# A change to a kernel

A Trainium2 kernel in Tile. Each change is traced through the code before it is run; then its result is given, and at the end why.

## The inputs

From the reference program:

~~~python
D_MODEL = 1024
BATCH = 1
SEQ = 2048
DEPTH = 2
HEAD_DIM = 64
ATTN_WIDTH = D_MODEL
N_Q_HEADS = ATTN_WIDTH // HEAD_DIM
N_KV_HEADS = N_Q_HEADS // 4
Q_PER_KV = N_Q_HEADS // N_KV_HEADS
KV_WIDTH = N_KV_HEADS * HEAD_DIM
WINDOW = 128
ATTN_BLOCK = 128
D_INNER = D_MODEL
SSM_HEAD_DIM = 64
N_SSM_HEADS = D_INNER // SSM_HEAD_DIM
N_SSM_GROUPS = 2
SSM_HEADS_PER_GROUP = N_SSM_HEADS // N_SSM_GROUPS
D_STATE = 128
CONV_WIDTH = 4
CHUNK = 128
CONV_CH = D_INNER + 2 * N_SSM_GROUPS * D_STATE
MIX_WIDTH = ATTN_WIDTH + D_INNER
IN_SPLITS = tuple(int(s) for s in np.cumsum([ATTN_WIDTH, KV_WIDTH, KV_WIDTH, ATTN_WIDTH, D_INNER, CONV_CH]))
IN_WIDTH = IN_SPLITS[-1] + N_SSM_HEADS
DEEPNORM_ALPHA = (2.0 * DEPTH) ** 0.25
DEEPNORM_BETA = (8.0 * DEPTH) ** -0.25
LN_EPS = 1e-5
RMS_EPS = 1e-5
kernel_name = "hybrid_swa_sink_ssd_deepnorm"
_drawn_inputs = setup_inputs
def setup_inputs(seed: int = 0) -> dict:
    key = jax.random.key(seed)
    ks = jax.random.split(key, 12)
    f32 = jnp.float32
    x = jax.random.normal(ks[0], (BATCH, SEQ, D_MODEL), f32)
    w_in = jax.random.normal(ks[1], (DEPTH, D_MODEL, IN_WIDTH), f32) * D_MODEL ** -0.5
    conv_w = jax.random.normal(ks[2], (DEPTH, CONV_WIDTH, CONV_CH), f32) * CONV_WIDTH ** -0.5
    conv_b = jax.random.normal(ks[3], (DEPTH, CONV_CH), f32) * 0.02
    dt0 = jnp.exp(jax.random.uniform(ks[4], (DEPTH, N_SSM_HEADS), f32) * (jnp.log(0.1) - jnp.log(0.001)) + jnp.log(0.001))
    dt_bias = dt0 + jnp.log(-jnp.expm1(-dt0))
    a_log = jnp.log(jax.random.uniform(ks[5], (DEPTH, N_SSM_HEADS), f32, 1.0, 16.0))
    d_skip = 1.0 + 0.1 * jax.random.normal(ks[6], (DEPTH, N_SSM_HEADS), f32)
    ssm_norm_w = 1.0 + 0.02 * jax.random.normal(ks[7], (DEPTH, D_INNER), f32)
    sinks = jax.random.normal(ks[8], (DEPTH, N_Q_HEADS), f32)
    w_out = jax.random.normal(ks[9], (DEPTH, MIX_WIDTH, D_MODEL), f32) * (MIX_WIDTH ** -0.5 * DEEPNORM_BETA)
    ln_g = 1.0 + 0.02 * jax.random.normal(ks[10], (DEPTH, D_MODEL), f32)
    ln_b = 0.02 * jax.random.normal(ks[11], (DEPTH, D_MODEL), f32)
    return {"x": x, "w_in": w_in, "conv_w": conv_w, "conv_b": conv_b, "dt_bias": dt_bias,
            "a_log": a_log, "d_skip": d_skip, "ssm_norm_w": ssm_norm_w, "sinks": sinks,
            "w_out": w_out, "ln_g": ln_g, "ln_b": ln_b}
def setup_inputs(seed=0):
    import zlib
    import numpy as np
    out = dict(_drawn_inputs(seed))
    spreads = {}
    factors = {'conv_b': 5.864, 'ssm_norm_w': 8.0, 'sinks': 67.087}
    for name, (base, spread) in spreads.items():
        noise = np.random.default_rng([zlib.crc32(name.encode()), seed]).standard_normal(out[name].shape)
        drawn = base * np.exp(spread * noise) if base else spread * noise
        out[name] = __import__('jax').numpy.asarray(drawn.astype(out[name].dtype))
    for name, factor in factors.items():
        out[name] = (out[name] * factor).astype(out[name].dtype)
    return out
~~~

## The kernel

This version passes the check below.

~~~python
from contextlib import ExitStack
import numpy as np
import concourse.bass as bass
import concourse.tile as tile
from concourse import mybir
from concourse.masks import make_identity
from concourse._compat import with_exitstack
F32 = mybir.dt.float32
F32R = mybir.dt.float32r
BF16 = mybir.dt.bfloat16
U8 = mybir.dt.uint8
AF = mybir.ActivationFunctionType
ALU = mybir.AluOpType
AX = mybir.AxisListType
P = 128
D = 1024
SEQ = 2048
DEPTH = 2
CH = 512
NCH = SEQ // CH
NB = CH // P
KT = D // P
ALPHA = (2.0 * DEPTH) ** 0.25
EPS = 1e-5
NEG = -1.0e30
WP = 512
GB = 1
@with_exitstack
def trunk(ctx, tc, a):
    nc = tc.nc
    PS = bass.MemoryType.PSUM
    const = ctx.enter_context(tc.tile_pool(name="const", bufs=1))
    lay = ctx.enter_context(tc.tile_pool(name="lay", bufs=2))
    xp = ctx.enter_context(tc.tile_pool(name="xp", bufs=1))
    wp = ctx.enter_context(tc.tile_pool(name="wp", bufs=3))
    ap_ = ctx.enter_context(tc.tile_pool(name="attn", bufs=2))
    sp = ctx.enter_context(tc.tile_pool(name="ssm", bufs=1))
    tp = ctx.enter_context(tc.tile_pool(name="tmp", bufs=2))
    sm = ctx.enter_context(tc.tile_pool(name="small", bufs=2))
    dram = ctx.enter_context(tc.tile_pool(name="dram", bufs=1, space=bass.MemoryType.DRAM))
    ps_acc = ctx.enter_context(tc.tile_pool(name="ps_acc", bufs=4, space=PS))
    ps_cm = ctx.enter_context(tc.tile_pool(name="ps_cm", bufs=2, space=PS))
    ps_mx = ctx.enter_context(tc.tile_pool(name="ps_mx", bufs=2, space=PS))
    def bank(pool, name):
        return pool.tile([P, 512], F32, name=name, tag="bank")
    h_dram = [dram.tile([CH, D], F32, name=f"h{c}") for c in range(NCH)]
    def w_load(src, n):
        t = wp.tile([P, WP], F32, name="wr")
        t = t[:, 0:n]
        nc.sync.dma_start(out=t if len(src.shape) == 2 else t.rearrange("p (k n) -> p k n", k=src.shape[1]), in_=src)
        return t
    ident = const.tile([P, P], F32, name="ident")
    make_identity(nc, ident)
    triu = const.tile([P, P], F32, name="triu")
    nc.sync.dma_start(out=triu, in_=a["triu"])
    triq = const.tile([P, P], F32, name="triq")
    nc.vector.tensor_scalar(out=triq, in0=triu, scalar1=0.25, scalar2=None, op0=ALU.mult)
    ones = const.tile([P, P], F32, name="ones")
    nc.vector.memset(ones, 1.0)
    low = const.tile([P, P], U8, name="low")
    nc.vector.tensor_copy(out=low, in_=w_load(a["low"], P))
    dh = const.tile([P, 16], F32, name="dh")
    nc.sync.dma_start(out=dh, in_=a["dh"])
    selc = const.tile([P, NB, P], F32R, name="selc")
    selc_f = w_load(a["selc"], 512)
    nc.vector.tensor_copy(out=selc, in_=selc_f.rearrange("p (c l) -> p c l", c=NB))
    zero = wp.tile([P, WP], F32, name="wr")[:, 0:192]
    nc.vector.memset(zero, 0.0)
    mhalf = const.tile([P, NB], F32, name="mhalf")
    nc.vector.memset(mhalf, -0.5)
    vw = []
    for i in range(3):
        pair = []
        for s in "hl":
            t = const.tile([P, 192], F32R, name=f"vw{s}{i}")
            nc.vector.tensor_copy(out=t, in_=zero)
            pair.append(t)
        vw.append(pair)
    kcar = [const.tile([P, 2, P], F32R, name=f"kc{i}") for i in range(4)]
    state = [const.tile([P, 512], F32, name=f"st{i}") for i in range(2)]
    halo = const.tile([P, 12, 3], F32, name="halo")
    cnt = {"w": 0, "vw": 0}
    def split(dst_h, dst_l, src, eng):
        if eng == "act":
            nc.scalar.copy(out=dst_h, in_=src)
        elif eng == "pool":
            nc.gpsimd.tensor_copy(out=dst_h, in_=src)
        else:
            nc.vector.tensor_copy(out=dst_h, in_=src)
        nc.vector.tensor_tensor(out=dst_l, in0=src, in1=dst_h.bitcast(F32), op=ALU.subtract)
    def w_split(dsrc, n, scale=None):
        src = w_load(dsrc, n)
        h = wp.tile([P, WP], F32R, name="wh")
        l = wp.tile([P, WP], F32R, name="wl")
        hs, ls = h[:, 0:n], l[:, 0:n]
        if scale is None:
            cnt["w"] += 1
            split(hs, ls, src, "act")
        else:
            nc.scalar.activation(out=hs, in_=src, func=AF.Copy, scale=scale)
            nc.vector.scalar_tensor_tensor(out=ls, in0=src, scalar=scale, in1=hs.bitcast(F32),
                                           op0=ALU.mult, op1=ALU.subtract)
        return hs, ls
    def layer_consts(L):
        c = {}
        t = lay.tile([P, 64], F32, name="rows")
        nc.sync.dma_start(out=t, in_=a["rows"][L])
        c["dtb"] = t[:, 0:16]
        c["aexp"] = lay.tile([P, 16], F32, name="aexp")
        nc.scalar.activation(out=c["aexp"], in_=t[:, 16:32], func=AF.Exp)
        c["dsk"] = lay.tile([P, 16], F32, name="dsk")
        nc.vector.tensor_scalar(out=c["dsk"], in0=t[:, 32:48], scalar1=0.5, scalar2=None, op0=ALU.mult)
        c["nsink"] = lay.tile([P, 16], F32, name="nsink")
        nc.vector.tensor_scalar(out=c["nsink"], in0=t[:, 48:64], scalar1=-1.0, scalar2=None, op0=ALU.mult)
        c["conv"] = lay.tile([P, 12, 5], F32, name="conv")
        nc.sync.dma_start(out=c["conv"], in_=a["conv"][L])
        c["nw"] = lay.tile([P, 8], F32, name="nw")
        nc.sync.dma_start(out=c["nw"], in_=a["nw"][L])
        return c
    def x_tiles():
        xh = [xp.tile([P, 4, CH], F32R, name=f"xh{i}") for i in range(2)]
        xl = [xp.tile([P, 4, CH], F32R, name=f"xl{i}") for i in range(2)]
        return xh, xl
    def stage_x(L, c):
        xh, xl = x_tiles()
        if L == 0:
            for k in range(KT):
                src = w_load(a["xT"][c][:, k, :], CH)
                split(xh[k // 4][:, k % 4, :], xl[k // 4][:, k % 4, :], src, "act")
        else:
            for b in range(NB):
                for kk in range(2):
                    r = w_load(h_dram[c][b * P:(b + 1) * P, kk * 512:(kk + 1) * 512], 512)
                    ps = bank(ps_mx, "ps_xt")
                    for k in range(4):
                        o = k * P
                        nc.tensor.transpose(out=ps[:, k * P:(k + 1) * P], in_=r[:, o:o + P], identity=ident)
                    pv = ps.rearrange("p (k t) -> p k t", k=4)
                    split(xh[kk][:, :, b * P:(b + 1) * P], xl[kk][:, :, b * P:(b + 1) * P], pv, "act")
        X = [(xh[k // 4][:, k % 4, :], xl[k // 4][:, k % 4, :]) for k in range(KT)]
        racc = []
        for b in range(NB):
            r = xp.tile([P, D], F32, name=f"racc{b}")
            src = a["xtok"][c * CH + b * P:c * CH + (b + 1) * P, :] if L == 0 else h_dram[c][b * P:(b + 1) * P, :]
            nc.sync.dma_start(out=r, in_=src)
            racc.append(r)
        return X, racc
    def proj_cm(X, wsrc, ps):
        for half in range(2):
            wh, wl = w_split(wsrc[:, half * 4:half * 4 + 4, :], 512)
            for kk in range(4):
                k = half * 4 + kk
                xh, xl = X[k]
                s = slice(kk * P, (kk + 1) * P)
                nc.tensor.matmul(out=ps, lhsT=wh[:, s], rhs=xh, start=(k == 0), stop=False)
                nc.tensor.matmul(out=ps, lhsT=wh[:, s], rhs=xl, start=False, stop=False)
                nc.tensor.matmul(out=ps, lhsT=wl[:, s], rhs=xh, start=False, stop=(k == KT - 1))
    def proj_tok(X, banks, k, wh, wl):
        for b in range(NB):
            xh, xl = X[k]
            s = slice(b * P, (b + 1) * P)
            nc.tensor.matmul(out=banks[b], lhsT=xh[:, s], rhs=wh, start=(k == 0), stop=False)
            nc.tensor.matmul(out=banks[b], lhsT=xh[:, s], rhs=wl, start=False, stop=False)
            nc.tensor.matmul(out=banks[b], lhsT=xl[:, s], rhs=wh, start=False, stop=(k == KT - 1))
    def stage_vdt(L, lc, X):
        banks = [bank(ps_acc, "ps_v") for _ in range(NB)]
        for k in range(KT):
            wh, wl = w_split(a["wvdt"][L][:, k, :], 272)
            proj_tok(X, [t[:, 0:272] for t in banks], k, wh, wl)
        vr = []
        dtr = sm.tile([P, NB, 16], F32, name="dtr", bufs=1)
        for b in range(NB):
            nc.vector.tensor_tensor(out=dtr[:, b, :], in0=banks[b][:, 256:272], in1=lc["dtb"], op=ALU.add)
            v = ap_.tile([P, 256], F32, name="vr", bufs=5)
            nc.scalar.copy(out=v, in_=banks[b][:, 0:256])
            vr.append(v)
        x = dtr.rearrange("p b h -> p (b h)")
        def t64(name):
            return sm.tile([P, 64], F32, name=name, bufs=1 if name[:2] in ("sp", "dt") and name not in ("dte", "dth") else 2)
        e, s, s2, q = t64("sp_e"), t64("sp_s"), t64("sp_s2"), t64("sp_q")
        nc.scalar.activation(out=e, in_=x, func=AF.Abs)
        nc.scalar.activation(out=e, in_=e, func=AF.Exp, scale=-1.0)
        nc.vector.tensor_scalar(out=s, in0=e, scalar1=2.0, scalar2=None, op0=ALU.add)
        nc.vector.reciprocal(out=s, in_=s)
        nc.vector.tensor_tensor(out=s, in0=s, in1=e, op=ALU.mult)
        nc.vector.tensor_tensor(out=s2, in0=s, in1=s, op=ALU.mult)
        nc.vector.tensor_scalar(out=q, in0=s2, scalar1=1.0 / 15, scalar2=None, op0=ALU.mult)
        for n in (13, 11, 9, 7, 5, 3):
            nc.vector.scalar_tensor_tensor(out=q, in0=q, scalar=1.0 / n, in1=s2, op0=ALU.add, op1=ALU.mult)
        nc.vector.scalar_tensor_tensor(out=q, in0=q, scalar=1.0, in1=s, op0=ALU.add, op1=ALU.mult)
        nc.vector.tensor_scalar(out=s, in0=x, scalar1=0.0, scalar2=None, op0=ALU.max)
        dt = t64("dt")
        nc.vector.scalar_tensor_tensor(out=dt, in0=q, scalar=2.0, in1=s, op0=ALU.mult, op1=ALU.add)
        da = sm.tile([P, 2, NB, 16], F32, name="da", bufs=1)
        nc.vector.scalar_tensor_tensor(out=da[:, 0], in0=dt.rearrange("p (b h) -> p b h", b=NB), scalar=-1.0,
                                       in1=lc["aexp"].unsqueeze(1).broadcast_to([P, NB, 16]),
                                       op0=ALU.mult, op1=ALU.mult)
        nc.vector.tensor_copy(out=da[:, 1], in_=da[:, 0])
        daf = da.rearrange("p u b h -> p (u b h)")
        ps = bank(ps_mx, "ps_da")
        nc.tensor.matmul(out=ps[:, 0:64], lhsT=triu, rhs=daf[:, 0:64], start=True, stop=True)
        nc.tensor.matmul(out=ps[:, 64:128], lhsT=ones, rhs=daf[:, 0:64], start=True, stop=True)
        nc.tensor.matmul(out=ps[:, 128:256], lhsT=daf, rhs=triu, start=True, stop=True)
        d = {}
        d["nacs"] = t64("nacs")
        nc.vector.tensor_scalar(out=d["nacs"], in0=ps[:, 0:64], scalar1=-1.0, scalar2=None, op0=ALU.mult)
        d["expA"] = t64("expA")
        nc.scalar.activation(out=d["expA"], in_=ps[:, 0:64], func=AF.Exp)
        nc.vector.tensor_scalar(out=d["expA"], in0=d["expA"], scalar1=0.5, scalar2=None, op0=ALU.mult)
        d["cdec"] = t64("cdec")
        nc.scalar.activation(out=d["cdec"], in_=ps[:, 64:128], func=AF.Exp)
        d["dte"] = t64("dte")
        nc.vector.tensor_tensor(out=d["dte"], in0=ps[:, 64:128], in1=d["nacs"], op=ALU.add)
        nc.scalar.activation(out=d["dte"], in_=d["dte"], func=AF.Exp)
        nc.vector.scalar_tensor_tensor(out=d["dte"], in0=d["dte"], scalar=0.25, in1=dt, op0=ALU.mult, op1=ALU.mult)
        d["dth"] = t64("dth")
        nc.vector.tensor_scalar(out=d["dth"], in0=dt, scalar1=0.5, scalar2=None, op0=ALU.mult)
        at = sm.tile([P, P], F32R, name="acsT")
        nc.vector.tensor_copy(out=at, in_=ps[:, 128:256])
        nc.vector.tensor_tensor(out=at[64:128], in0=ps[64:128, 128:256], in1=at.bitcast(F32)[64:128], op=ALU.subtract)
        d["acsT"] = at
        return vr, d
    def stage_k(L, c, pr, X):
        ps = bank(ps_cm, "ps_k")
        proj_cm(X, a["wcm"][L, pr], ps)
        kts = []
        for i in range(2):
            kv = 2 * pr + i
            kt = ap_.tile([P, 2, P + CH], F32R, name="kt", bufs=2)
            kf = kt.bitcast(F32)
            s, o = (slice(0, 64), slice(64, 128)) if i == 0 else (slice(64, 128), slice(0, 64))
            if c > 0:
                nc.gpsimd.tensor_copy(out=kt[:, :, 0:P], in_=kcar[kv].bitcast(F32))
            nc.scalar.copy(out=kt[s, 0, P:], in_=ps[s])
            nc.vector.tensor_tensor(out=kt[s, 1, P:], in0=ps[s], in1=kf[s, 0, P:], op=ALU.subtract)
            nc.scalar.copy(out=kt[o, 0, P:], in_=ps[s])
            nc.vector.tensor_copy(out=kt[o, 1, P:], in_=kf[s, 1, P:])
            nc.gpsimd.tensor_copy(out=kcar[kv], in_=kf[:, :, CH:CH + P])
            kts.append(kt)
        return kts
    def silu2(ps, name, pool, tag, bufs):
        th = tp.tile([P, 512], F32, name="th", bufs=1)
        nc.scalar.activation(out=th, in_=ps, func=AF.Tanh, scale=0.5)
        z = pool.tile([P, 512], F32, name=name, tag=tag, bufs=bufs)
        nc.vector.scalar_tensor_tensor(out=z, in0=th, scalar=1.0, in1=ps, op0=ALU.add, op1=ALU.mult)
        return z
    def proj_a(L, kv, X):
        qs, zs = [], []
        for j in range(2):
            ps = bank(ps_cm, "ps_q")
            proj_cm(X, a["wcm"][L, 2 + kv * 2 + j], ps)
            q = ap_.tile([P, 2, CH], F32R, name="q", bufs=3)
            qf = q.bitcast(F32)
            u, v = slice(0, 64), slice(64, 128)
            nc.scalar.activation(out=q[u, 0], in_=ps[u], func=AF.Copy, scale=0.125)
            nc.scalar.activation(out=q[v, 1], in_=ps[v], func=AF.Copy, scale=0.125)
            nc.vector.scalar_tensor_tensor(out=q[v, 0], in0=ps[u], scalar=0.125, in1=qf[u, 0],
                                           op0=ALU.mult, op1=ALU.subtract)
            nc.vector.scalar_tensor_tensor(out=q[u, 1], in0=ps[v], scalar=0.125, in1=qf[v, 1],
                                           op0=ALU.mult, op1=ALU.subtract)
            qs.append(q)
        for j in range(2):
            ps = bank(ps_cm, "ps_z")
            proj_cm(X, a["wcm"][L, 10 + kv * 2 + j], ps)
            zs.append(silu2(ps, "zsa", ap_, "zsa", 3))
        return qs, zs
    def v_window(v, kv):
        w = vw[cnt["vw"] % 3]
        cnt["vw"] += 1
        s = v[:, kv * 64:(kv + 1) * 64]
        nc.gpsimd.tensor_copy(out=w[0][:, 64:128], in_=s)
        nc.gpsimd.tensor_tensor(out=w[1][:, 64:128], in0=s, in1=w[0].bitcast(F32)[:, 64:128], op=ALU.subtract)
        return w
    def mix_a(L, lc, c, kv, vr, vprev, kt, qs, zs, mixt):
        bias = ap_.tile([P, 4, P], F32, name="bias", bufs=1)
        nc.sync.dma_start(out=bias, in_=a["bias"][kv])
        ns = lc["nsink"][:, kv * 4:kv * 4 + 4]
        wprev = v_window(vprev, kv) if c > 0 else None
        for b in range(NB):
            first = c == 0 and b == 0
            s4 = tp.tile([P, 4, P], F32, name="e4", bufs=3)
            if first:
                nc.gpsimd.memset(s4, NEG)
            blk = slice(b * P, (b + 1) * P)
            for j in range(2):
                ps = bank(ps_mx, "ps_s").rearrange("p (h u k) -> p h u k", h=2, u=2)
                for i in range(2):
                    if first:
                        ko, ks = ps[:, i, 1, :], slice(P, 2 * P)
                    else:
                        ko, ks = ps[:, i].rearrange("p u k -> p (u k)"), slice(b * P, b * P + 2 * P)
                    nc.tensor.matmul(out=ko, lhsT=qs[j][:, i, blk], rhs=kt[:, 0, ks], start=True, stop=False)
                    nc.tensor.matmul(out=ko, lhsT=qs[j][:, i, blk], rhs=kt[:, 1, ks], start=False, stop=True)
                sj = s4[:, 2 * j:2 * j + 2, :]
                if not first:
                    nc.scalar.copy(out=sj, in_=ps[:, :, 0, :])
                nc.vector.copy_predicated(out=sj, mask=low.unsqueeze(1).broadcast_to([P, 2, P]), data=ps[:, :, 1, :])
            m = sm.tile([P, 4], F32, name="m")
            for h in range(4):
                nc.vector.tensor_tensor_reduce(out=s4[:, h, :], in0=s4[:, h, :], in1=bias[:, h, :], scale=1.0,
                                               scalar=-3.0e38, op0=ALU.add, op1=ALU.max, accum_out=m[:, h:h + 1])
            nm = sm.tile([P, 4], F32, name="nm")
            nc.vector.scalar_tensor_tensor(out=nm, in0=m, scalar=-1.0, in1=ns, op0=ALU.mult, op1=ALU.min)
            es = sm.tile([P, 4], F32, name="es")
            nc.vector.tensor_tensor(out=es, in0=nm, in1=ns, op=ALU.subtract)
            nc.scalar.activation(out=es, in_=es, func=AF.Exp)
            den = sm.tile([P, 4], F32, name="den")
            for h in range(4):
                nc.scalar.activation(out=s4[:, h, :], in_=s4[:, h, :], func=AF.Exp, bias=nm[:, h:h + 1],
                                     accum_out=den[:, h:h + 1])
            nc.vector.tensor_tensor(out=den, in0=den, in1=es, op=ALU.add)
            nc.vector.reciprocal(out=den, in_=den)
            nc.vector.scalar_tensor_tensor(out=s4, in0=s4, scalar=0.5, in1=den.unsqueeze(2).broadcast_to([P, 4, P]),
                                           op0=ALU.mult, op1=ALU.mult)
            pt = bank(ps_mx, "ps_pt")
            for h in range(4):
                nc.tensor.transpose(out=pt[:, h * P:(h + 1) * P], in_=s4[:, h, :], identity=ident)
            ph = tp.tile([P, 4, P], F32R, name="fh")
            pl = tp.tile([P, 4, P], F32R, name="fl")
            split(ph, pl, pt.rearrange("p (h q) -> p h q", h=4), "act")
            wcur = v_window(vr[b], kv)
            terms = []
            if not first:
                gh = tp.tile([P, 4, P], F32R, name="gh", bufs=GB)
                gl = tp.tile([P, 4, P], F32R, name="gl", bufs=GB)
                for o, i in ((gh, ph), (gl, pl)):
                    nc.gpsimd.affine_select(out=o, in_=i.bitcast(F32), pattern=[[0, 4], [-1, P]],
                                            compare_op=ALU.is_ge, fill=0.0, base=-1, channel_multiplier=1)
                for i in (ph, pl):
                    nc.gpsimd.affine_select(out=i, in_=i.bitcast(F32), pattern=[[0, 4], [1, P]],
                                            compare_op=ALU.is_ge, fill=0.0, base=0, channel_multiplier=-1)
                terms += [(wprev[0], gh), (wprev[1], gh), (wprev[0], gl)]
            terms += [(wcur[0], ph), (wcur[1], ph), (wcur[0], pl)]
            po = bank(ps_mx, "ps_o")[:, 0:256].rearrange("p (j q) -> p j q", j=2)
            n = 0
            for w, pp in terms:
                for i in range(2):
                    nc.tensor.matmul(out=po, lhsT=w[:, 64 - 64 * i:192 - 64 * i],
                                     rhs=pp[:, i::2, :], start=(n == 0), stop=(n == 2 * len(terms) - 1))
                    n += 1
            t = tp.tile([P, 2, P], F32, name="yy")
            for j in range(2):
                nc.vector.tensor_tensor(out=t[:, j, :], in0=po[:, j, :], in1=zs[j][:, blk], op=ALU.mult)
            e0 = (kv % 2) * 2
            nc.scalar.copy(out=mixt[b][:, 0, e0:e0 + 2, :], in_=t)
            nc.vector.tensor_tensor(out=mixt[b][:, 1, e0:e0 + 2, :], in0=t,
                                    in1=mixt[b].bitcast(F32)[:, 0, e0:e0 + 2, :], op=ALU.subtract)
            wprev = wcur
    def new_mixt():
        return [xp.tile([P, 2, 4, P], F32R, name="mixt", bufs=4) for _ in range(NB)]
    def out_proj(L, grp, mixt, racc, evac, nw=None):
        for dh in range(2):
            banks = [bank(ps_acc, "ps_out") for _ in range(NB)]
            for e in range(4):
                wh, wl = w_split(a["wo"][L, grp, dh][:, e, :], 512, None if nw is None else nw[:, e:e + 1])
                for b in range(NB):
                    mh, ml = mixt[b][:, 0, e, :], mixt[b][:, 1, e, :]
                    nc.tensor.matmul(out=banks[b], lhsT=mh, rhs=wh, start=(e == 0), stop=False)
                    nc.tensor.matmul(out=banks[b], lhsT=mh, rhs=wl, start=False, stop=False)
                    nc.tensor.matmul(out=banks[b], lhsT=ml, rhs=wh, start=False, stop=(e == 3))
            for b in range(NB):
                evac(b, racc[b][:, dh * 512:(dh + 1) * 512], banks[b])
    def proj_s(L, lc, c, g, X, d):
        o = {}
        cl = {}
        xs_tok = sp.tile([P, NB, 512], F32, name="xs_tok")
        bt = [sp.tile([P, NB, P], F32R, name=f"bt{s}") for s in "hl"]
        for i in (4, 5, 0, 1, 2, 3):
            ti = g * 6 + i
            ps = bank(ps_cm, "ps_xbc")
            proj_cm(X, a["wcm"][L, 18 + ti], ps)
            raw = sp.tile([P, CH + 3], F32, name="craw", bufs=2)
            if c == 0:
                nc.gpsimd.memset(raw[:, 0:3], 0.0)
            else:
                nc.gpsimd.tensor_copy(out=raw[:, 0:3], in_=halo[:, ti, :])
            nc.scalar.copy(out=raw[:, 3:], in_=ps)
            nc.gpsimd.tensor_copy(out=halo[:, ti, :], in_=raw[:, CH:CH + 3])
            cw = lc["conv"][:, ti, :]
            acc = sp.tile([P, CH], F32, name="cacc", bufs=2)
            nc.scalar.activation(out=acc, in_=ps, func=AF.Identity, scale=cw[:, 3:4], bias=cw[:, 4:5])
            for j in range(3):
                nc.vector.scalar_tensor_tensor(out=acc, in0=raw[:, j:j + CH], scalar=cw[:, j:j + 1], in1=acc,
                                               op0=ALU.mult, op1=ALU.add)
            th = tp.tile([P, 512], F32, name="th", bufs=1)
            nc.scalar.activation(out=th, in_=acc, func=AF.Tanh, scale=0.5)
            nc.vector.scalar_tensor_tensor(out=acc, in0=th, scalar=1.0, in1=acc, op0=ALU.add, op1=ALU.mult)
            cl[i] = acc
            if i != 5:
                pt = bank(ps_mx, "ps_xt2")
                for b in range(NB):
                    nc.tensor.transpose(out=pt[:, b * P:(b + 1) * P], in_=acc[:, b * P:(b + 1) * P], identity=ident)
                pv = pt.rearrange("p (b n) -> p b n", b=NB)
                if i == 4:
                    split(bt[0], bt[1], pv, "act")
                else:
                    nc.scalar.copy(out=xs_tok[:, :, i * P:(i + 1) * P], in_=pv)
            else:
                ch_, cl_ = [sp.tile([P, CH], F32R, name=f"ct{s}") for s in "hl"]
                split(ch_, cl_, acc, "act")
                pc = bank(ps_mx, "ps_cb")
                for b in range(NB):
                    s = slice(b * P, (b + 1) * P)
                    nc.tensor.matmul(out=pc[:, s], lhsT=cl[4][:, s], rhs=acc[:, s], start=True, stop=True)
                cbm = sp.tile([P, NB, P], F32, name="cbm")
                nc.vector.tensor_tensor(out=cbm, in0=pc.rearrange("p (b l) -> p b l", b=NB),
                                        in1=triq.unsqueeze(1).broadcast_to([P, NB, P]), op=ALU.mult)
                o["cbm"] = cbm
                o["ct"] = (ch_, cl_)
        o["bt"] = bt
        o["xs"] = xs_tok
        banks = [bank(ps_acc, "ps_zs") for _ in range(NB)]
        for k in range(KT):
            wh, wl = w_split(a["wz"][L, g][:, k, :], 512)
            proj_tok(X, banks, k, wh, wl)
        o["zs"] = [silu2(banks[b], "zss", sp, "zss", 4) for b in range(NB)]
        return o
    def mix_s(L, lc, c, g, d, o, mixt):
        sel = [sp.tile([P, 4, P], F32R, name=f"sel{u}") for u in range(2)]
        for u in range(2):
            h0 = g * 8 + u * 4
            nc.gpsimd.tensor_tensor(out=sel[u], in0=d["acsT"].bitcast(F32).unsqueeze(1).broadcast_to([P, 4, P]),
                                    in1=dh[:, h0:h0 + 4].unsqueeze(2).broadcast_to([P, 4, P]), op=ALU.mult)
        ssq = sm.tile([P, NB], F32, name="ssq")
        for b in range(NB):
            blk = slice(b * P, (b + 1) * P)
            hs = slice(b * 16 + g * 8, b * 16 + g * 8 + 8)
            first = c == 0 and b == 0
            last = c == NCH - 1 and b == NB - 1
            xs = o["xs"][:, b, :].rearrange("p (h q) -> p h q", h=8)
            def bc(t):
                return t.unsqueeze(2).broadcast_to([P, 8, 64])
            xdt = tp.tile([P, 8, 64], F32, name="xx")
            nc.gpsimd.tensor_tensor(out=xdt, in0=xs, in1=bc(d["dth"][:, hs]), op=ALU.mult)
            yd = None
            es = []
            for u in range(2):
                pe = bank(ps_mx, "ps_e")
                nc.tensor.matmul(out=pe, lhsT=selc[:, b, :], rhs=sel[u], start=True, stop=True)
                e4 = tp.tile([P, 4, P], F32, name="e4", bufs=3)
                for h in range(4):
                    q = b * 16 + g * 8 + u * 4 + h
                    nc.vector.tensor_scalar(out=e4[:, h, :], in0=pe[:, h * P:(h + 1) * P],
                                            scalar1=d["nacs"][:, q:q + 1], scalar2=0.0, op0=ALU.add, op1=ALU.min)
                nc.scalar.activation(out=e4, in_=e4, func=AF.Exp)
                eng = nc.vector if u == 0 else nc.gpsimd
                eng.tensor_tensor(out=e4, in0=e4, in1=o["cbm"][:, b, :].unsqueeze(1).broadcast_to([P, 4, P]),
                                  op=ALU.mult)
                es.append(e4)
            yd = bank(ps_mx, "ps_yd")
            for h in range(8):
                nc.tensor.matmul(out=yd[:, h * 64:(h + 1) * 64], lhsT=es[h // 4][:, h % 4, :], rhs=xdt[:, h, :],
                                 start=True, stop=True)
            y = tp.tile([P, 512], F32, name="yy", bufs=2)
            yv = y.rearrange("p (h q) -> p h q", h=8)
            nc.gpsimd.tensor_tensor(out=yv, in0=xs, in1=bc(lc["dsk"][:, g * 8:g * 8 + 8]), op=ALU.mult)
            nc.vector.tensor_tensor(out=y, in0=y, in1=yd, op=ALU.add)
            if not first:
                sh = tp.tile([P, 512], F32R, name="gh", bufs=GB)
                sl = tp.tile([P, 512], F32R, name="gl", bufs=GB)
                split(sh, sl, state[g], "act")
                yo = bank(ps_mx, "ps_yo")
                ch_, cl_ = o["ct"]
                nc.tensor.matmul(out=yo, lhsT=ch_[:, blk], rhs=sh, start=True, stop=False)
                nc.tensor.matmul(out=yo, lhsT=ch_[:, blk], rhs=sl, start=False, stop=False)
                nc.tensor.matmul(out=yo, lhsT=cl_[:, blk], rhs=sh, start=False, stop=True)
                t1 = tp.tile([P, 8, 64], F32, name="xx")
                nc.vector.tensor_tensor(out=t1, in0=yo.rearrange("p (h q) -> p h q", h=8), in1=bc(d["expA"][:, hs]),
                                        op=ALU.mult)
                nc.gpsimd.tensor_tensor(out=yv, in0=yv, in1=t1, op=ALU.add)
            if not last:
                xd = tp.tile([P, 8, 64], F32, name="xx")
                nc.gpsimd.tensor_tensor(out=xd, in0=xs, in1=bc(d["dte"][:, hs]), op=ALU.mult)
                xh = tp.tile([P, 512], F32R, name="fh")
                xl = tp.tile([P, 512], F32R, name="fl")
                split(xh, xl, xd.rearrange("p h q -> p (h q)"), "act")
                stp = bank(ps_mx, "ps_st")
                bh, bl = o["bt"]
                nc.tensor.matmul(out=stp, lhsT=bh[:, b, :], rhs=xh, start=True, stop=False)
                nc.tensor.matmul(out=stp, lhsT=bh[:, b, :], rhs=xl, start=False, stop=False)
                nc.tensor.matmul(out=stp, lhsT=bl[:, b, :], rhs=xh, start=False, stop=True)
                sv = state[g].rearrange("p (h q) -> p h q", h=8)
                if first:
                    nc.vector.tensor_copy(out=state[g], in_=stp)
                else:
                    nc.gpsimd.tensor_tensor(out=sv, in0=sv, in1=bc(d["cdec"][:, hs]), op=ALU.mult)
                    nc.vector.tensor_tensor(out=state[g], in0=state[g], in1=stp, op=ALU.add)
            nc.gpsimd.tensor_tensor(out=y, in0=y, in1=o["zs"][b], op=ALU.mult)
            junk = tp.tile([P, 512], F32, name="th", bufs=1)
            nc.scalar.activation(out=junk, in_=y, func=AF.Square, accum_out=ssq[:, b:b + 1])
            pg = bank(ps_mx, "ps_g")
            for e in range(4):
                nc.tensor.transpose(out=pg[:, e * P:(e + 1) * P], in_=y[:, e * P:(e + 1) * P], identity=ident)
            split(mixt[b][:, 0], mixt[b][:, 1], pg.rearrange("p (e t) -> p e t", e=4), "act")
        rstd = sm.tile([P, NB], F32, name="rstd")
        nc.vector.tensor_scalar(out=rstd, in0=ssq, scalar1=1.0 / 2048, scalar2=EPS, op0=ALU.mult, op1=ALU.add)
        nc.gpsimd.tensor_tensor(out=rstd, in0=rstd, in1=mhalf, op=ALU.pow)
        nc.vector.tensor_scalar(out=rstd, in0=rstd, scalar1=0.5, scalar2=None, op0=ALU.mult)
        return rstd
    def norm_store(L, c, racc):
        for b in range(NB):
            r = racc[b]
            st = sm.tile([P, 2, 6], F32, name="bst")
            for i in range(2):
                nc.vector.bn_stats(out=st[:, i, :], in_=r[:, i * 512:(i + 1) * 512])
            mv = sm.tile([P, 2], F32, name="bmv")
            nc.vector.bn_aggr(out=mv, in_=st)
            rs = sm.tile([P, 1], F32, name="brs")
            nc.vector.tensor_scalar(out=rs, in0=mv[:, 1:2], scalar1=EPS, scalar2=None, op0=ALU.add)
            nc.gpsimd.tensor_tensor(out=rs, in0=rs, in1=mhalf[:, 0:1], op=ALU.pow)
            nc.vector.tensor_scalar(out=r, in0=r, scalar1=mv[:, 0:1], scalar2=rs, op0=ALU.subtract, op1=ALU.mult)
        for i in range(2):
            cs = slice(i * 512, (i + 1) * 512)
            gt = w_load(a["lng"][L][:, cs], 512)
            bt = w_load(a["lnb"][L][:, cs], 512)
            for b in range(NB):
                r = racc[b][:, cs]
                nc.gpsimd.tensor_tensor(out=r, in0=r, in1=gt, op=ALU.mult)
                nc.gpsimd.tensor_tensor(out=r, in0=r, in1=bt, op=ALU.add)
                if L == DEPTH - 1:
                    dst = a["out"][c * CH + b * P:c * CH + (b + 1) * P, cs]
                else:
                    dst = h_dram[c][b * P:(b + 1) * P, cs]
                nc.sync.dma_start(out=dst, in_=r)
    for L in range(DEPTH):
        lc = layer_consts(L)
        vprev = None
        for c in range(NCH):
            X, racc = stage_x(L, c)
            vr, d = stage_vdt(L, lc, X)
            for half in range(2):
                kts = stage_k(L, c, half, X)
                mixt = new_mixt()
                for i in range(2):
                    kv = half * 2 + i
                    qs, zs = proj_a(L, kv, X)
                    mix_a(L, lc, c, kv, vr, vprev, kts[i], qs, zs, mixt)
                def ev_a(b, r, ps, half=half):
                    if half == 0:
                        nc.vector.scalar_tensor_tensor(out=r, in0=r, scalar=ALPHA, in1=ps, op0=ALU.mult, op1=ALU.add)
                    else:
                        nc.vector.tensor_tensor(out=r, in0=r, in1=ps, op=ALU.add)
                out_proj(L, half, mixt, racc, ev_a)
                o = proj_s(L, lc, c, half, X, d)
                mixt = new_mixt()
                rstd = mix_s(L, lc, c, half, d, o, mixt)
                def ev_s(b, r, ps, rstd=rstd):
                    nc.vector.scalar_tensor_tensor(out=r, in0=ps, scalar=rstd[:, b:b + 1], in1=r,
                                                   op0=ALU.mult, op1=ALU.add)
                out_proj(L, 2 + half, mixt, racc, ev_s, lc["nw"][:, half * 4:half * 4 + 4])
            vprev = vr[NB - 1]
            norm_store(L, c, racc)
def _layout(x, w_in, conv_w, conv_b, dt_bias, a_log, d_skip, ssm_norm_w, sinks, w_out, ln_g, ln_b):
    f = np.float32
    x = np.asarray(x, f)[0]
    w_in = np.asarray(w_in, f)
    w_out = np.asarray(w_out, f)
    A = {}
    A["xT"] = x.T.reshape(KT, P, NCH, CH).transpose(2, 1, 0, 3)
    A["xtok"] = x
    cols = [1024 + 128 * i for i in range(2)] + [128 * i for i in range(8)] + [1536 + 128 * i for i in range(8)]
    for g in range(2):
        cols += [3584 + g * 512 + 128 * i for i in range(4)] + [4608 + g * 128, 4864 + g * 128]
    wk = w_in.reshape(DEPTH, KT, P, -1).transpose(0, 2, 1, 3)
    A["wcm"] = np.stack([wk[:, :, :, s:s + P] for s in cols], 1)
    A["wvdt"] = np.concatenate([wk[..., 1280:1536], wk[..., 5120:5136]], -1)
    A["wz"] = np.stack([wk[..., 2560 + g * 512:3072 + g * 512] for g in range(2)], 1)
    A["wo"] = w_out.reshape(DEPTH, 4, 4, P, 2, 512).transpose(0, 1, 4, 3, 2, 5)
    rows = np.concatenate([np.asarray(t, f) for t in (dt_bias, a_log, d_skip, sinks)], 1)
    A["rows"] = np.broadcast_to(rows[:, None, :], (DEPTH, P, 64))
    cv = np.concatenate([np.asarray(conv_w, f), np.asarray(conv_b, f)[:, None, :]], 1)
    order = []
    for g in range(2):
        order += [g * 512 + 128 * i for i in range(4)] + [1024 + g * 128, 1280 + g * 128]
    A["conv"] = np.stack([cv[:, :, s:s + P] for s in order], 1).transpose(0, 3, 1, 2)
    A["nw"] = np.asarray(ssm_norm_w, f).reshape(DEPTH, 8, P).transpose(0, 2, 1)
    A["lng"] = np.broadcast_to(np.asarray(ln_g, f)[:, None, :], (DEPTH, P, D))
    A["lnb"] = np.broadcast_to(np.asarray(ln_b, f)[:, None, :], (DEPTH, P, D))
    slopes = np.exp2(-8.0 * np.arange(1, 17, dtype=f) / 16).astype(f)
    i = np.arange(P)
    dist = ((i[:, None] - i[None, :]) % P).astype(f)
    A["bias"] = (-(slopes.reshape(4, 1, 4, 1) * dist[None, :, None, :])).astype(f)
    A["triu"] = (i[:, None] <= i[None, :]).astype(f)
    A["low"] = (i[None, :] <= i[:, None]).astype(f)
    r = np.arange(P)
    A["dh"] = (r[:, None] % 16 == np.arange(16)[None, :]).astype(f)
    A["selc"] = np.repeat(((r[:, None] % 64) // 16 == np.arange(4)[None, :]).astype(f), P, axis=1)
    return {k: np.ascontiguousarray(v) for k, v in A.items()}
def kernel(**inputs):
    import concourse.bacc as bacc
    from concourse.bass_utils import run_bass_kernel_spmd
    nc = bacc.Bacc("TRN2", target_bir_lowering=False, num_devices=1)
    arrays = _layout(**inputs)
    a = {n: nc.dram_tensor(n, v.shape, mybir.dt.from_np(v.dtype), kind="ExternalInput").ap()
         for n, v in arrays.items()}
    a["out"] = nc.dram_tensor("out", (SEQ, D), F32, kind="ExternalOutput").ap()
    with tile.TileContext(nc) as tc:
        trunk(tc, a)
    r = run_bass_kernel_spmd(nc, [arrays], core_ids=[0])
    return r.results[0]["out"].reshape(1, SEQ, D)
~~~

## The check

Each version is built for the chip and then run in the instruction-level simulator with its race detector on. The run must end, and the outputs must be finite and agree with the reference within bounds. A version can fail by a data race, a semaphore race, a deadlock, NaN or inf, wrong values, a read of memory that it has not written, or a refusal by the build. The simulator fills memory that was never written with NaN and refuses most reads of bytes that still belong to an earlier tile. Tile gives a tile its slot at its first write; tiles of one tag take their slots in the order in which the code first writes them, while other ready work may be reordered; a deadlock over slots is found when the kernel is built. The race detector takes semaphore waits and drains, with what follows from them, as order. Queue order serves between TensorE's matmuls and transposes, except in the row-tile case below; on another engine it does not order a compute instruction's write after an earlier compute instruction's read, whatever the distance. It also counts as data races, when nothing orders them, two engines on one PSUM bank and 32-partition quadrant, reads included; two matmuls from different row tiles of one tiling mode into one bank and quadrant; and two Pool instructions in which different Q7 cores both read or both write the same 16 partitions, the cores being counted from each operand's start partition. A wait on an engine's compute instruction covers its earlier compute instructions. Most reads of SBUF or PSUM bytes last written under another tensor's name are refused, padding included.

## Change 1, to the kernel above

~~~diff
--- before.py
+++ after.py
@@ -24,7 +24,14 @@
 EPS = 1e-5
 NEG = -1.0e30
 WP = 512
+TCKW = {'schedule_with_timeline_sim': True}
 GB = 1
+LAG = 2
+NS = 1
+TAG = {"ps_s": "s", "ps_e": "s", "ps_da": "s", "ps_pt": "t", "ps_yd": "t", "ps_st": "t", "ps_o": "o", "ps_yo": "o",
+       "ps_g": "o"}
+CB = 4
+PJ = 5
 @with_exitstack
 def trunk(ctx, tc, a):
     nc = tc.nc
@@ -38,11 +45,14 @@
     tp = ctx.enter_context(tc.tile_pool(name="tmp", bufs=2))
     sm = ctx.enter_context(tc.tile_pool(name="small", bufs=2))
     dram = ctx.enter_context(tc.tile_pool(name="dram", bufs=1, space=bass.MemoryType.DRAM))
-    ps_acc = ctx.enter_context(tc.tile_pool(name="ps_acc", bufs=4, space=PS))
-    ps_cm = ctx.enter_context(tc.tile_pool(name="ps_cm", bufs=2, space=PS))
-    ps_mx = ctx.enter_context(tc.tile_pool(name="ps_mx", bufs=2, space=PS))
+    ps_pj = ctx.enter_context(tc.tile_pool(name="ps_pj", bufs=PJ, space=PS))
+    ps_mx = ctx.enter_context(tc.tile_pool(name="ps_mx", bufs=1, space=PS))
+    ps_acc = ps_cm = ps_pj
     def bank(pool, name):
-        return pool.tile([P, 512], F32, name=name, tag="bank")
+        if pool is ps_pj:
+            return pool.tile([P, 512], F32, name=name, tag="bank")
+        tag = TAG[name]
+        return pool.tile([P, 512], F32, name=name, tag=tag, bufs=NS if tag == "s" else 1)
     h_dram = [dram.tile([CH, D], F32, name=f"h{c}") for c in range(NCH)]
     def w_load(src, n):
         t = wp.tile([P, WP], F32, name="wr")
@@ -131,20 +141,22 @@
             for b in range(NB):
                 for kk in range(2):
                     r = w_load(h_dram[c][b * P:(b + 1) * P, kk * 512:(kk + 1) * 512], 512)
-                    ps = bank(ps_mx, "ps_xt")
+                    ps = bank(ps_pj, "ps_xt")
                     for k in range(4):
                         o = k * P
                         nc.tensor.transpose(out=ps[:, k * P:(k + 1) * P], in_=r[:, o:o + P], identity=ident)
                     pv = ps.rearrange("p (k t) -> p k t", k=4)
                     split(xh[kk][:, :, b * P:(b + 1) * P], xl[kk][:, :, b * P:(b + 1) * P], pv, "act")
         X = [(xh[k // 4][:, k % 4, :], xl[k // 4][:, k % 4, :]) for k in range(KT)]
+        return X
+    def load_res(L, c):
         racc = []
         for b in range(NB):
             r = xp.tile([P, D], F32, name=f"racc{b}")
             src = a["xtok"][c * CH + b * P:c * CH + (b + 1) * P, :] if L == 0 else h_dram[c][b * P:(b + 1) * P, :]
             nc.sync.dma_start(out=r, in_=src)
             racc.append(r)
-        return X, racc
+        return racc
     def proj_cm(X, wsrc, ps):
         for half in range(2):
             wh, wl = w_split(wsrc[:, half * 4:half * 4 + 4, :], 512)
@@ -365,29 +377,10 @@
         cl = {}
         xs_tok = sp.tile([P, NB, 512], F32, name="xs_tok")
         bt = [sp.tile([P, NB, P], F32R, name=f"bt{s}") for s in "hl"]
-        for i in (4, 5, 0, 1, 2, 3):
-            ti = g * 6 + i
-            ps = bank(ps_cm, "ps_xbc")
-            proj_cm(X, a["wcm"][L, 18 + ti], ps)
-            raw = sp.tile([P, CH + 3], F32, name="craw", bufs=2)
-            if c == 0:
-                nc.gpsimd.memset(raw[:, 0:3], 0.0)
-            else:
-                nc.gpsimd.tensor_copy(out=raw[:, 0:3], in_=halo[:, ti, :])
-            nc.scalar.copy(out=raw[:, 3:], in_=ps)
-            nc.gpsimd.tensor_copy(out=halo[:, ti, :], in_=raw[:, CH:CH + 3])
-            cw = lc["conv"][:, ti, :]
-            acc = sp.tile([P, CH], F32, name="cacc", bufs=2)
-            nc.scalar.activation(out=acc, in_=ps, func=AF.Identity, scale=cw[:, 3:4], bias=cw[:, 4:5])
-            for j in range(3):
-                nc.vector.scalar_tensor_tensor(out=acc, in0=raw[:, j:j + CH], scalar=cw[:, j:j + 1], in1=acc,
-                                               op0=ALU.mult, op1=ALU.add)
-            th = tp.tile([P, 512], F32, name="th", bufs=1)
-            nc.scalar.activation(out=th, in_=acc, func=AF.Tanh, scale=0.5)
-            nc.vector.scalar_tensor_tensor(out=acc, in0=th, scalar=1.0, in1=acc, op0=ALU.add, op1=ALU.mult)
-            cl[i] = acc
+        todo = []
+        def post(i, acc):
             if i != 5:
-                pt = bank(ps_mx, "ps_xt2")
+                pt = bank(ps_pj, "ps_xt2")
                 for b in range(NB):
                     nc.tensor.transpose(out=pt[:, b * P:(b + 1) * P], in_=acc[:, b * P:(b + 1) * P], identity=ident)
                 pv = pt.rearrange("p (b n) -> p b n", b=NB)
@@ -398,7 +391,7 @@
             else:
                 ch_, cl_ = [sp.tile([P, CH], F32R, name=f"ct{s}") for s in "hl"]
                 split(ch_, cl_, acc, "act")
-                pc = bank(ps_mx, "ps_cb")
+                pc = bank(ps_pj, "ps_cb")
                 for b in range(NB):
                     s = slice(b * P, (b + 1) * P)
                     nc.tensor.matmul(out=pc[:, s], lhsT=cl[4][:, s], rhs=acc[:, s], start=True, stop=True)
@@ -407,10 +400,35 @@
                                         in1=triq.unsqueeze(1).broadcast_to([P, NB, P]), op=ALU.mult)
                 o["cbm"] = cbm
                 o["ct"] = (ch_, cl_)
+        for i in (4, 5, 0, 1, 2, 3):
+            ti = g * 6 + i
+            ps = bank(ps_cm, "ps_xbc")
+            proj_cm(X, a["wcm"][L, 18 + ti], ps)
+            cw = lc["conv"][:, ti, :]
+            acc = sp.tile([P, CH], F32, name="cacc", bufs=CB)
+            nc.scalar.activation(out=acc, in_=ps, func=AF.Identity, scale=cw[:, 3:4], bias=cw[:, 4:5])
+            for j in range(2, -1, -1):
+                m = 3 - j
+                nc.vector.scalar_tensor_tensor(out=acc[:, m:], in0=ps[:, 0:CH - m], scalar=cw[:, j:j + 1],
+                                               in1=acc[:, m:], op0=ALU.mult, op1=ALU.add)
+                if c > 0:
+                    nc.vector.scalar_tensor_tensor(out=acc[:, 0:m], in0=halo[:, ti, j:3], scalar=cw[:, j:j + 1],
+                                                   in1=acc[:, 0:m], op0=ALU.mult, op1=ALU.add)
+            nc.scalar.copy(out=halo[:, ti, :], in_=ps[:, CH - 3:CH])
+            th = tp.tile([P, 512], F32, name="th", bufs=1)
+            nc.scalar.activation(out=th, in_=acc, func=AF.Tanh, scale=0.5)
+            nc.vector.scalar_tensor_tensor(out=acc, in0=th, scalar=1.0, in1=acc, op0=ALU.add, op1=ALU.mult)
+            cl[i] = acc
+            todo.append((i, acc))
+            if len(todo) > LAG:
+                post(*todo.pop(0))
         o["bt"] = bt
         o["xs"] = xs_tok
         banks = [bank(ps_acc, "ps_zs") for _ in range(NB)]
         for k in range(KT):
+            if k == 4:
+                while todo:
+                    post(*todo.pop(0))
             wh, wl = w_split(a["wz"][L, g][:, k, :], 512)
             proj_tok(X, banks, k, wh, wl)
         o["zs"] = [silu2(banks[b], "zss", sp, "zss", 4) for b in range(NB)]
@@ -522,34 +540,46 @@
                 else:
                     dst = h_dram[c][b * P:(b + 1) * P, cs]
                 nc.sync.dma_start(out=dst, in_=r)
+    def ev_alpha(b, r, ps):
+        nc.vector.scalar_tensor_tensor(out=r, in0=r, scalar=ALPHA, in1=ps, op0=ALU.mult, op1=ALU.add)
+    def ev_add(b, r, ps):
+        nc.vector.tensor_tensor(out=r, in0=r, in1=ps, op=ALU.add)
+    def ev_rstd(rstd):
+        def ev(b, r, ps):
+            nc.vector.scalar_tensor_tensor(out=r, in0=ps, scalar=rstd[:, b:b + 1], in1=r, op0=ALU.mult, op1=ALU.add)
+        return ev
+    late = []
+    def flush():
+        while late:
+            late.pop(0)()
     for L in range(DEPTH):
         lc = layer_consts(L)
         vprev = None
         for c in range(NCH):
-            X, racc = stage_x(L, c)
+            X = stage_x(L, c)
             vr, d = stage_vdt(L, lc, X)
             for half in range(2):
                 kts = stage_k(L, c, half, X)
+                qs, zs = proj_a(L, half * 2, X)
+                flush()
+                if half == 0:
+                    racc = load_res(L, c)
                 mixt = new_mixt()
-                for i in range(2):
-                    kv = half * 2 + i
-                    qs, zs = proj_a(L, kv, X)
-                    mix_a(L, lc, c, kv, vr, vprev, kts[i], qs, zs, mixt)
-                def ev_a(b, r, ps, half=half):
-                    if half == 0:
-                        nc.vector.scalar_tensor_tensor(out=r, in0=r, scalar=ALPHA, in1=ps, op0=ALU.mult, op1=ALU.add)
-                    else:
-                        nc.vector.tensor_tensor(out=r, in0=r, in1=ps, op=ALU.add)
-                out_proj(L, half, mixt, racc, ev_a)
+                mix_a(L, lc, c, half * 2, vr, vprev, kts[0], qs, zs, mixt)
+                qs, zs = proj_a(L, half * 2 + 1, X)
+                mix_a(L, lc, c, half * 2 + 1, vr, vprev, kts[1], qs, zs, mixt)
                 o = proj_s(L, lc, c, half, X, d)
+                out_proj(L, half, mixt, racc, ev_alpha if half == 0 else ev_add)
                 mixt = new_mixt()
                 rstd = mix_s(L, lc, c, half, d, o, mixt)
-                def ev_s(b, r, ps, rstd=rstd):
-                    nc.vector.scalar_tensor_tensor(out=r, in0=ps, scalar=rstd[:, b:b + 1], in1=r,
-                                                   op0=ALU.mult, op1=ALU.add)
-                out_proj(L, 2 + half, mixt, racc, ev_s, lc["nw"][:, half * 4:half * 4 + 4])
+                def tail(L=L, c=c, half=half, mixt=mixt, racc=racc, rstd=rstd, lc=lc):
+                    out_proj(L, 2 + half, mixt, racc, ev_rstd(rstd), lc["nw"][:, half * 4:half * 4 + 4])
+                    if half == 1:
+                        norm_store(L, c, racc)
+                late.append(tail)
             vprev = vr[NB - 1]
-            norm_store(L, c, racc)
+        if L == DEPTH - 1:
+            flush()
 def _layout(x, w_in, conv_w, conv_b, dt_bias, a_log, d_skip, ssm_norm_w, sinks, w_out, ln_g, ln_b):
     f = np.float32
     x = np.asarray(x, f)[0]
@@ -594,7 +624,7 @@
     a = {n: nc.dram_tensor(n, v.shape, mybir.dt.from_np(v.dtype), kind="ExternalInput").ap()
          for n, v in arrays.items()}
     a["out"] = nc.dram_tensor("out", (SEQ, D), F32, kind="ExternalOutput").ap()
-    with tile.TileContext(nc) as tc:
+    with tile.TileContext(nc, **TCKW) as tc:
         trunk(tc, a)
     r = run_bass_kernel_spmd(nc, [arrays], core_ids=[0])
     return r.results[0]["out"].reshape(1, SEQ, D)
~~~

### Trace

1. The diff, hunk by hunk.
- Constants: `TCKW`, `LAG = 2`, `NS = 1`, `TAG`, `CB = 4`, `PJ = 5`.
- PSUM pools: `ps_pj` (tag "bank", 5 slots) replaces `ps_acc` and `ps_cm`; `ps_mx` has tags s, t, o with one slot each.
- `stage_x`: `ps_xt` moves to `ps_pj`; the residual load becomes `load_res`.
- `proj_s`: `craw` is removed; the convolution reads `ps` and `halo` directly; transposes and `ps_cb` move into `post`, deferred by `todo`; `cacc` gets 4 slots.
- Main loop: first attention `proj_a` before `flush()`; attention `out_proj` after `proj_s`; SSM `out_proj` and `norm_store` deferred into `late`.
- `TileContext` gets `schedule_with_timeline_sim`.

2. PSUM space and names. 5 + 1 + 1 + 1 = 8 banks, the number per partition. The names still taken from `ps_mx` are ps_da, ps_s, ps_pt, ps_o, ps_e, ps_yd, ps_yo, ps_st, ps_g; all nine are keys of `TAG`.

3. One slot per `ps_mx` tag: is a tile's last reader waiting on a later tile of its tag?
- Tag s: `ps_s` j=0 is released by the copy and `copy_predicated` into `s4` before j=1. `ps_e` u=0 is released by four `tensor_scalar` ops into `e4` (3 slots). `ps_da` is read only inside `stage_vdt`.
- Tag t: `ps_yd` is read by `y + yd`, which needs only a `yy` slot; `ps_st` follows and is read by the state update.
- Tag o: `ps_yo` is read into `t1`; `ps_g` is read by `split(mixt[b]...)`, and the next block's `ps_yo` waits for that. The mixt slot is checked in step 6.
No reader here depends on its successor.

4. Tag "bank" in `proj_s`. Order i = 4, 5, 0, 1, 2, 3. `post` fires when `todo` holds 3: post(4) after i=0, post(5) after i=1, post(0) after i=2, post(1) after i=3; 2 and 3 remain until `k == 4`. There the four `ps_zs` banks are mid-accumulation, leaving 5 − 4 = 1 slot. post(2) takes it, `nc.scalar.copy(out=xs_tok...)` frees it, post(3) reuses it. That copy needs `xs_tok`, first written at post(0) and last read, in its previous life, by the earlier `mix_s`. The fifth slot is what lets this finish. Each `pt` is its own tile in its own bank, so its transposes clear no written-bits of the `ps_zs` groups.

5. `cacc` with 4 slots. First writes: acc4, acc5, acc0, acc1 fill the four. post(5) reads `cl[4]` and acc5 right after the i=1 trip. acc2 then needs a slot, and both acc4 and acc5 have their last readers earlier in code. With `LAG = 2`, acc4 lives until acc1 is written: four live, exactly `CB`. SBUF: `cacc` grows by 2 × 2048 bytes, `craw` gives back 2 × 2060 or more padded, so the total does not rise.

6. `mixt` with 4 slots, each `new_mixt()` takes all four. Per half: A (attention) is written in `mix_a`, read by `out_proj(L, half, ...)` after `proj_s`; S is written in `mix_s` after that; S is read by `tail`, run at the next `flush()`, which stands before the next `mix_a`. So each set's last reader precedes the next set's first write. Between A's writes and its `out_proj` sits `proj_s`, which touches no `mixt`. Between S and `tail` sit `stage_x`, `stage_vdt`, `stage_k`, `proj_a`. Do those wait on something `tail` holds?
- `xh`/`xl` (1 slot): last read in `proj_s` of the previous half 1, earlier.
- `kt` (2), `q` (3), `zsa` (3): earlier sets are consumed by earlier `mix_a`. The second `proj_a` finds the first pair's readers already written.
- `vr` (5): `vprev` plus four new.
- `dte`, `dth`, `nacs`, `acsT` (2 slots): `tail` reads none.
- `rstd` (2 slots): one pending at a time.
- `lc["nw"]`: `lay` has 2 slots and two layers, and `tail` binds `lc=lc`.
No cycle appears.

7. `racc` (1 slot per name). At half 0, `flush()` runs the previous chunk's tail with `norm_store` and its stores, and only then `racc = load_res(L, c)`. Order of updates for a chunk: `ev_alpha` (attention 0), at half 1 `flush()` adds SSM 0, `ev_add` adds attention 1, the next flush adds SSM 1, then the norm. ALPHA is applied first and once; the sum equals the old one. `tail` binds `racc`, `mixt`, `rstd`, `L`, `c`, `half` as defaults.

8. `h_dram` across the layer edge. `stage_x(1, 0)` reads `h_dram[0]`, written at the flush in (0, 1). The tail of (0, 3) runs in (1, 0) half 0 and writes `h_dram[3]`, which is first read in (1, 3). Layer 1 stores go to `a["out"]`, and `if L == DEPTH - 1: flush()` emits the last tail.

9. Convolution values. The old code had raw[t+3] = ps[t], so tap j reads raw[t+j] = ps[t−m] with m = 3 − j. New: `acc[:, m:]` takes `ps[:, 0:CH - m]`, matching. For t < m, raw[t+j] = halo[t+j], indices j..2, which is `halo[:, ti, j:3]`, length m. For j=0, m=3: acc[0:3] uses halo[0:3]; j=2, m=1: acc[0:1] uses halo[2:3]. At c = 0 the term is skipped, equal to the removed memset, also in layer 1. Is `halo` written before being read? `nc.scalar.copy(out=halo[:, ti, :], in_=ps[:, CH - 3:CH])` runs at every c, after that trip's reads, and c=1 reads what c=0 wrote for the same ti.

10. Operand legality. The new `scalar_tensor_tensor` has one PSUM tensor input, which the Trainium skill, "PSUM — Partial Sum Buffer", gives as VectorE's limit. The halo form has SBUF inputs and pointer scalar all starting at partition 0. Offsets are whole fp32 elements. GpSimd no longer touches this path.

11. Two engines on the `ps_xbc` bank. Earlier only ScalarE read it. Now ScalarE's Identity reads it, VectorE reads it three times, then ScalarE copies the halo. The same page counts reader against reader on one bank and quadrant as a collision. The VectorE ops wait on the Identity through `acc`. The halo copy at c > 0 waits on the halo reads as a write after read; the last of them (j=0) follows the last `ps` read on VectorE, and a wait covers earlier instructions of that engine. At c = 0 no halo read exists, so only Tile's bank tracking orders the copy against the VectorE reads: it serialises any same-bank pair of two engines within one tensor, and both read the same tile `ps`. That supplies the wait.

12. Removed waits: those through `craw` vanish with it, and nothing else relied on them. The lines behind `schedule_with_timeline_sim` are not printed; the data edges traced above, and Tile's bank edge in step 11, hold in any order.

13. Weighing. Slot counts close exactly (`PJ` 5, `CB` 4, `mixt` 4), values match, and every moved read has an earlier writer. The riskiest new access is the halo copy from `ps` at c = 0 beside VectorE's reads of that bank, closed by both reading the single tile from `ps = bank(ps_cm, "ps_xbc")`. The remaining risks are a slot deadlock under the new schedule with one spare bank, then a build refusal of the option. The version should pass.

Verdict before the run: it passes the check (chance of passing: 77 in 100).

### Result

The version passed the check.

## Why change 1 passed

A near version deadlocked:

~~~text
DeadlockException: Deadlock detected!
Tile ps_v_186 (needed by I-202, InstMatmult from kernel.py::166) is waiting for a slot of tag 'bank' of pool 'ps_pj' (bufs=3); all of that tag's slots are held by ps_v_183, ps_v_184, ps_v_185.
Tile bias_1042 (needed by I-1043, InstDMACopy from kernel.py::280) is waiting for a slot of tag 'bias' (without tag= or offset=, a tile's tag is its name) of pool 'attn' (bufs=1); all of that tag's slots are held by bias_615.
Tile racc0_4868 (needed by I-4869, InstDMACopy from kernel.py::149) is waiting for a slot of tag 'racc0' (without tag= or offset=, a tile's tag is its name) of pool 'xp' (bufs=1); all of that tag's slots are held by racc0_603.
[cut]
~~~

From that version to this one (the hunks that bear on the fault; 3 others are left out):

~~~diff
--- before.py
+++ after.py
@@ -25,7 +25,12 @@
 NEG = -1.0e30
 WP = 512
+TCKW = {'schedule_with_timeline_sim': True}
 GB = 1
+LAG = 2
+NS = 1
+TAG = {"ps_s": "s", "ps_e": "s", "ps_da": "s", "ps_pt": "t", "ps_yd": "t", "ps_st": "t", "ps_o": "o", "ps_yo": "o",
+       "ps_g": "o"}
 CB = 4
-PJ = 3
+PJ = 5
 @with_exitstack
 def trunk(ctx, tc, a):
@@ -42,8 +47,11 @@
     dram = ctx.enter_context(tc.tile_pool(name="dram", bufs=1, space=bass.MemoryType.DRAM))
     ps_pj = ctx.enter_context(tc.tile_pool(name="ps_pj", bufs=PJ, space=PS))
-    ps_mx = ctx.enter_context(tc.tile_pool(name="ps_mx", bufs=8 - PJ, space=PS))
+    ps_mx = ctx.enter_context(tc.tile_pool(name="ps_mx", bufs=1, space=PS))
     ps_acc = ps_cm = ps_pj
     def bank(pool, name):
-        return pool.tile([P, 512], F32, name=name, tag="bank")
+        if pool is ps_pj:
+            return pool.tile([P, 512], F32, name=name, tag="bank")
+        tag = TAG[name]
+        return pool.tile([P, 512], F32, name=name, tag=tag, bufs=NS if tag == "s" else 1)
     h_dram = [dram.tile([CH, D], F32, name=f"h{c}") for c in range(NCH)]
     def w_load(src, n):
~~~

The near version failed at the merged pool. `ps_acc = ps_cm = ps_pj` puts every projection bank under one tag, and `stage_vdt`, `out_proj` and the `ps_zs` loop each keep `NB` = 4 banks accumulating together. `PJ = 5` covers those four, and the one-slot tags s, t and o of `ps_mx` bring the total to 5 + 3 = 8 banks. The earlier kernel had `ps_acc` with `bufs=4` to itself.

The near version had `PJ = 3`. Its message shows `ps_v_186` waiting at the matmul I-202 while `ps_v_183`, `ps_v_184` and `ps_v_185` hold all three slots. These are the tiles of `banks = [bank(ps_acc, "ps_v") for _ in range(NB)]`.

The message is cut, so the rest of the cycle is likely, taken from the code. The three banks are read only after k = 7. The `wh` and `wl` tiles of k = 0 stay live until the fourth bank's matmuls read them, and likewise those of k = 1 and 2. Since `wp` has `bufs=3`, k = 3 gets no weights. The `bias` and `racc0` waits likely follow from this.

The rule comes from the code and the message: a tag needs as many slots as it has tiles that must be live together. That deadlock was found at build, so no program resulted. No run with `PJ = 4` is shown.

On a chip. No chip run of this version is shown, and a pass in the simulator leaves that open.

The trace in hindsight. Step 4 decided it by counting four open banks against `PJ`; `stage_vdt`, where three slots fail, has the same four but went uncounted.

Step 4's "The fifth slot is what lets this finish" is false by the code. Trips k = 4 to 7 and `silu2` read nothing that `post` writes, so reordering can free a `ps_zs` bank. The need the code shows is four, which also undoes step 13's "close exactly" for `PJ`; the runs show only that three fails and five passes. Step 5's "four live, exactly `CB`", repeated in step 13, holds only in code order: `post(5)` reads nothing that the i = 1 trip writes, so reordering can free acc4 and acc5 before acc1 is written, and no run with a smaller `CB` is shown.

Step 12 rested on unprinted lines, and step 11 on Tile's bank tracking. The result settles, for the build and simulator, the slot deadlock, the schedule option and the halo copy at c = 0.

To carry over. When PSUM pools are merged under one tag, find each loop that opens several accumulation banks before reading any, and check that the slot count covers them. Include the slots of the operand tiles those banks share.
